# A change to a kernel

A Trainium2 kernel in raw Bass. Each change is traced through the code before it is run; then its result is given, and at the end why.

## The inputs

From the reference program:

~~~python
D_MODEL = 1024
BATCH = 1
SEQ = 256
DEPTH = 1
N_ATTN_HEADS = 8
SUB_HEAD_DIM = 64
V_HEAD_DIM = 2 * SUB_HEAD_DIM
ATTN_WIDTH = N_ATTN_HEADS * V_HEAD_DIM
ROPE_THETA = 10000.0
Q_BLOCK = 128
LAMBDA_BASE = 0.8
LAMBDA_AMP = 0.6
LAMBDA_RATE = 0.3
LRU_WIDTH = 1024
LRU_BLOCKS = 8
LRU_BLOCK_DIM = LRU_WIDTH // LRU_BLOCKS
CONV_WIDTH = 4
CONV_PAD_LEFT = (CONV_WIDTH - 1) // 2
CONV_PAD_RIGHT = CONV_WIDTH - 1 - CONV_PAD_LEFT
LRU_C = 8.0
N_DIRECTIONS = 2
N_GATED_BRANCHES = 2
PROJ_WIDTH = 3 * ATTN_WIDTH + 2 * LRU_WIDTH + N_GATED_BRANCHES * D_MODEL
SPLIT_POINTS = (ATTN_WIDTH, 2 * ATTN_WIDTH, 3 * ATTN_WIDTH,
                3 * ATTN_WIDTH + LRU_WIDTH, 3 * ATTN_WIDTH + 2 * LRU_WIDTH)
N_GROUPS = 4
EXPERTS_PER_GROUP = 4
N_EXPERTS = N_GROUPS * EXPERTS_PER_GROUP
TOP_K_IN_GROUP = 2
EXPERT_HIDDEN = 512
TOKEN_BLOCK = 128
RMS_EPS = 1e-6
DEPTH_2 = 2
HEAD_DIM = 64
N_HEADS = 4
BRANCH_WIDTH = N_HEADS * HEAD_DIM
N_BRANCHES = 4
MLA_Q_RANK = 192
MLA_V_DIM = 64
def setup_inputs(seed=0):
    out = dict(first_inputs(seed))
    for name, value in second_inputs(seed + 1).items():
        if name != "x":
            out[name + "_2"] = value
    return out
def setup_inputs(seed=0):
    import zlib
    import numpy as np
    out = dict(_drawn_inputs(seed))
    spreads = {}
    factors = {'q_norm_gain': 4.316,
     'k_norm_gain': 2.798,
     'lambda_k2': 5.161,
     'lru_ba': 8.0,
     'lru_bi': 5.261,
     'b_group_router': 4.428,
     'b_expert_router': 3.267,
     'mla_q_norm_2': 8.0,
     'mla_kv_norm_2': 8.0,
     'nsa_pos_2': 4.771,
     'nsa_b1_2': 8.0,
     'nsa_b2_2': 8.0,
     'b_merge_2': 8.0}
    for name, (base, spread) in spreads.items():
        noise = np.random.default_rng([zlib.crc32(name.encode()), seed]).standard_normal(out[name].shape)
        drawn = base * np.exp(spread * noise) if base else spread * noise
        out[name] = __import__('jax').numpy.asarray(drawn.astype(out[name].dtype))
    for name, factor in factors.items():
        out[name] = (out[name] * factor).astype(out[name].dtype)
    return out
~~~

## The kernel

This version passes the check below. Parts that the changes do not touch are left out, as marked.

~~~python
import math
from contextlib import ExitStack
import numpy as np
import concourse.bass as bass
from concourse import mybir
P = 128
SEQ = 256
NT = SEQ // P
D = 1024
NC = D // P
PROJ = 7168
HEADS = 8
SUB = 64
VD = 2 * SUB
# ... lines 15 to 22 left out
HD = 64
# ... lines 24 to 33 left out
DENSE, SPARSE, MEDIUM = 3, 12, 4
# ... lines 35 to 48 left out
    at, table = 0, {}
# ... lines 50 to 60 left out
    def __init__(self, eng, sem, base=0):
        self.eng, self.sem, self.base, self.n = eng, sem, base, 0
# ... lines 63 to 69 left out
def two_blocks(nc, w, out, dbg=None):
# ... lines 71 to 73 left out
    with ctx:
        def sb(name, shape, dt=f32):
            return ctx.enter_context(nc.sbuf_tensor(name, shape, dt))
        def sem(name):
            return ctx.enter_context(nc.semaphore(name))
        RAW_SLOTS, MORE_RAW, SPLIT_SLOTS = 4, (9, 10, 5, 6), 2
        raw = sb("weights_raw", [P, RAW_SLOTS, SLOT])
        whi = sb("weights_high", [P, SPLIT_SLOTS, SLOT], f32r)
        wlo = sb("weights_low", [P, SPLIT_SLOTS, SLOT], f32r)
        act_hi = sb("act_high", [P, NC, SEQ], f32r)
        act_lo = sb("act_low", [P, NC, SEQ], f32r)
        with nc.sbuf_tensor("mid_scratch", [P, 2 * SLOT], f32) as mid_scratch:
            pass
        mid_hi = sb("mid_high", [P, NC, SEQ], f32r)
        mid_lo = sb("mid_low", [P, NC, SEQ], f32r)
        x_tm = sb("x_tokens", [P, NT, D])
        par = sb("params", [P, N_PARAMS])
        tiny = sb("tiny", [P, 264])
        layer_par = sb("layer_params", [P, N_LAYER_PARAMS])
# ... lines 93 to 98 stand in the diff
            def over(name, n, dt=f32r):
                return overlay.enter_context(nc.sbuf_tensor(name, [P, n], dt))
            over("moe_scratch", 3 * SLOT, f32)
            whi_third, wlo_third = over("weights_high_third", SLOT), over("weights_low_third", SLOT)
            xn_hi, xn_lo = (over(name, SLOT)[:, :].rearrange("p (t n) -> p t n", t=NT) for name in ("xn_high", "xn_low"))
            picked = [[over(f"picked_{half}{b}", SLOT)[:, :].rearrange("p (c t) -> p c t", c=NC)
                       for half in ("high", "low")] for b in range(2)]
        with ExitStack() as overlay:
# ... lines 107 to 112 stand in the diff
        def fm(n):
            return slot(n).rearrange("p (c t) -> p c t", c=NC)
        def tm(n):
            return slot(n).rearrange("p (t n) -> p t n", t=NT)
        def prm(name, a=0, b=None):
            at, n = PARAMS[name]
            return par[:, at + a:at + (n if b is None else b)]
        def lpar(name, a=0, b=None):
            at, n = LAYER_PARAMS[name]
            return layer_par[:, at + a:at + (n if b is None else b)]
        def bank(b, n=1):
            return psum[:, b * 512:(b + n) * 512]
        ident = prm("ident")
# ... lines 126 to 134 left out
        tile_used = sem("tile_used")
# ... lines 136 to 141 left out
        x_rows = sem("x_rows_complete")
        out_rows = sem("first_rows_out")
# ... lines 144 to 146 left out
        src_ready = sem("turn_source")
# ... lines 148 to 208 left out
        ordered = sem("experts_ordered")
        one_hot = sem("one_hot")
        gathered = sem("gathered")
# ... lines 212 to 217 stand in the diff
        s_turn = sem("sparse_turned")
        s_hi = sem("sparse_hidden_high")
        s_lo = sem("sparse_hidden_low")
        s_out = sem("sparse_out")
# ... lines 222 to 226 left out
        def k_major(m, k0, c0, n=512):
            return m[k0:k0 + 512, c0:c0 + n].rearrange("(k p) n -> p k n", p=P)
# ... lines 229 to 236 left out
        T_LRUO = len(tiles)
# ... lines 238 to 243 left out
        T_MOE = len(tiles)
        tiles += [(None, 512)] * (6 * EXPERTS)
        T_LAYERS = len(tiles)
# ... lines 247 to 260 left out
        SMALL_AT, at = [], T_MOE + 32
# ... lines 262 to 277 left out
        def half_at(part, n):
            return slice(1024 * part, 1024 * part + 2 * n)
        def chunk_at(k, n):
            at = 1024 * (k // 2) + k % 2 * n
            return slice(at, at + n)
# ... lines 283 to 285 left out
        def halves_of(n, r=0):
            return 2 * n + r * 2
        def split_halves(n, r=0):
            return halves_of(n - sum(i < n for i in PLAIN), r)
        def load_tile(sp, i, r=0, source=None):
            before = i - RAW_SLOTS if r else max(earlier_in_slot(i), default=None)
            if before in PLAIN:
                sp.wait_ge(tile_used, halves_of(before + 1))
# ... lines 294 to 300 stand in the diff
        def high(act, i, r=0, parts=(0, 1)):
            n = tiles[i][1]
            raw_landed(act, i, r)
            for part in parts:
                cols = slice(2 * n * part, 2 * n * part + 2 * n)
                if i >= SPLIT_SLOTS:
                    act.wait_ge(tile_used, halves_of(before_in_ring(i), r) + part + 1)
                nc.scalar.activation(hi_tile(i)[:, half_at(part, n)], raw_tile(i, n)[:, cols], ACT.Copy)\
                    .then_inc(hi_ready, 1)
        def low(dve, i, r=0, parts=(0, 1)):
            n = tiles[i][1]
            for part in parts:
                cols = slice(2 * n * part, 2 * n * part + 2 * n)
                dve.wait_ge(hi_ready, split_halves(i, r) + part + 1)
                dve.tensor_tensor(lo_tile(i)[:, half_at(part, n)], raw_tile(i, n)[:, cols],
                                  hi_tile(i)[:, half_at(part, n)].bitcast(f32), ALU.subtract).then_inc(lo_ready, 1)
# ... lines 317 to 320 left out
        xn = tm(11)
# ... lines 322 to 324 left out
        def norm_act(act, k, t):
            nc.scalar.activation(tm(5)[:, t, :], x_tm[:, t, :], ACT.Square, accum_out=n_ss[:, t:t + 1])\
# ... lines 327 to 334 left out
        def norm_dve(dve, k, t):
            scale_dve(dve, k, t)
            dve.tensor_scalar(xn[:, t, :], x_tm[:, t, :], n_rs[:, t:t + 1], None, ALU.mult).then_inc(src_ready, 1)
        def rows_bank(c, t):
            return bank(4 + 2 * t + c // 4)[:, c % 4 * P:(c % 4 + 1) * P]
        def turn_rows_pe(pe, k, src, t):
            pe.wait_ge(src_ready, 2 * k + t + 1)
# ... lines 342 to 366 left out
        def turn_late_pe(pe, k, src, t):
            pe.wait_ge(src_ready, 2 * k + t + 1)
# ... lines 369 to 390 left out
        def passes(a_hi, a_lo, i):
            whole_hi, whole_lo = hi_tile(i), lo_tile(i)
            return ((a_hi, whole_hi), (a_hi, whole_lo), (a_lo, whole_hi))
# ... lines 394 to 396 left out
        def half_used(last, k):
            if k % 2:
                last.then_inc(tile_used, 1)
        def block_start(pe, g, rb=0):
            if g >= 2:
                pe.wait_ge(block_free[g % 2], g // 2 + rb)
        def token_tile(pe, i, g, h, a_hi, a_lo, r=0, rb=0, halves=2, k0=0, k1=4):
            n = tiles[i][1]
            if h == 0 and k0 == 0:
                block_start(pe, g, rb)
            for k in range(k0, k1):
                half_ready(pe, i, k, r)
                for t in range(NT):
                    for q, (a, b) in enumerate(passes(a_hi, a_lo, i)):
                        last = pe.matmul(pair(g)[:, t * 512:t * 512 + n], a[:, 4 * h + k, t * P:(t + 1) * P],
# ... lines 412 to 420 stand in the diff
                return pe.matmul(pair(g)[:, t * 512:t * 512 + n], a[:, c0 + 4 * h + k, t * P:(t + 1) * P],
                                 b[:, chunk_at(k, n)], start=(h == 0 and k == 0 and q == 0),
                                 stop=(h == halves - 1 and k == 3 and q == 2))
            if turn is None:
                for k in range(4):
                    if t == 0:
                        half_ready(pe, i, k, r)
                    for q in range(3):
                        last = one(k, q)
                    if t == NT - 1:
                        half_used(last, k)
                return last
            pe.wait_ge(turned_hi, 4 * turn + 2 * t + h + 1)
            for k in range(4):
                if t == 0:
                    half_ready(pe, i, k, r)
                for q in range(2):
                    one(k, q)
            pe.wait_ge(turned_lo, 4 * turn + 2 * t + h + 1)
            for k in range(4):
                last = one(k, 2)
                if t == NT - 1:
                    half_used(last, k)
            return last
        def first_feature_tile(pe, i, g, a_hi, a_lo, turn):
# ... lines 446 to 454 left out
            for k in range(4):
                if k % 2 == 0:
                    pe.wait_ge(turned_hi, 4 * turn + k // 2 + 1)
                half_ready(pe, i, k)
                some(k, (0, 1))
            for k in range(4):
                if k % 2 == 0:
                    pe.wait_ge(turned_lo, 4 * turn + k // 2 + 1)
# ... lines 463 to 465 left out
        def feature_tile(pe, i, g, h, a_hi, a_lo, r=0, rb=0, k0=0, k1=4):
# ... lines 467 to 502 left out
        def out_tiles(pe, i0, g0, a_hi, a_lo, merged_split, r=0, rb=0):
# ... lines 504 to 507 left out
            for t in range(NT):
                for j in range(2):
                    last = token_rows(pe, i0 + 2 + j, g0 + j, 1, t, a_hi, a_lo, r, rb)
                if t == 0:
                    last.then_inc(out_rows, 1)
        def add_rows(dve, t):
# ... lines 514 to 516 left out
            last.then_inc(x_rows, 1)
        def free_both(dve, count):
            dve.wait_ge(x_rows, count)
            for p in range(2):
                dve.nop().then_inc(block_free[p], 1)
        def first_pe(pe):
# ... lines 523 to 549 left out
            def fill(n):
                for _ in range(n):
# ... lines 552 to 554 left out
                    a_hi, a_lo = (act_hi, act_lo) if i < T_LRUO else (mid_hi, mid_lo)
# ... lines 556 to 569 left out
            def scores(g):
# ... lines 571 to 575 left out
                for hh in range(2):
                    for c in range(2):
                        rows = slice(c * SUB, (c + 1) * SUB)
# ... lines 579 to 620 left out
        def first_act(act):
# ... lines 622 to 634 left out
            def read_block(g):
                act.wait_ge(tile_used, halves_of(2 * g + 2))
# ... lines 637 to 771 left out
        def first_dve(dve):
# ... lines 773 to 941 left out
            def head_scale(t):
# ... lines 943 to 946 left out
                rows = o_tm[:, t, :].rearrange("p (m n) -> p m n", n=VD)
                dve.tensor_tensor(rows, rows, bc(rsq[:, sums], [P, 8, VD]), ALU.mult).then_inc(src_ready, 1)
# ... lines 949 to 991 left out
            dve.wait_ge(out_rows, 1)
            add_rows(dve, 0)
            dve.wait_ge(x_rows, 1)
            norm_dve(dve, 1, 0)
            lows(2)
            dve.wait_ge(tile_used, halves_of(T_OUT + 4))
# ... lines 998 to 1000 left out
        def gate_product(dve, g):
            dve.wait_ge(tile_used, halves_of(2 * g + 2))
# ... lines 1003 to 1034 left out
        place_rank = slot(1)[:, 64:64 + NT * EXPERTS].rearrange("p (t r) -> p t r", t=NT)
        second_rank = slot(1)[:, 96:96 + NT * EXPERTS].rearrange("p (t r) -> p t r", t=NT)
        along, across = slot(1)[:, 128:256], slot(1)[:, 256:257]
        tie_row, row_of = slot(1)[:, 257:273], slot(1)[:, 273:275]
# ... lines 1039 to 1044 stand in the diff
        one_hots = [m[:, 4:6, :] for m in (mid_hi, mid_lo)]
        y_stage = [tm(11)[:, b, :] for b in range(2)]
        def gate_at(i):
            return M0 + 6 if i == 0 else M0 + 4 + 6 * i if i < MEDIUM else SMALL_AT[i - MEDIUM]
# ... lines 1049 to 1057 left out
        def slots_of(i):
            return slice(i % 2 * P, i % 2 * P + P) if i < MEDIUM else slice(i % 4 * 64, i % 4 * 64 + 64)
        def members(q):
            return range(2 * q, 2 * q + 2) if q < 2 else range(4 * q - 4, 4 * q)
        DENSE_TILES = [(d, part, h) for d, part in ((1, "g"), (1, "u"), (1, "d"), (2, "g"), (2, "u"), (3, "g"), (3, "u"),
                                                    (2, "d"), (3, "d")) for h in range(2)]
        DENSE_AT = dict(zip(DENSE_TILES, [M0 + 28, M0 + 29, *AMID, *range(M0 + 92, M0 + 96)]))
        AMID_TILES = [[DENSE_TILES[2 + AMID.index(n)] for n in range(a + 4, a + 6 - j % 2)] for j, a in enumerate(SMALL_AT)]
        D_GATE, D_UP, D_DOWN = ([[M0 + 2 * z, M0 + 2 * z + 1]] + [[DENSE_AT[d, part, h] for h in range(2)]
                                                                  for d in range(1, DENSE + 1)]
# ... lines 1068 to 1072 left out
        def up_tile_by_rows(pe, i, g):
# ... lines 1074 to 1082 left out
            last.then_inc(tile_used, 2)
        def down_tile(pe, i, g, c0=0, halves=False, k0=0, k1=4):
# ... lines 1085 to 1103 left out
        def small_tile(pe, i, out, stationary, first, final):
# ... lines 1105 to 1111 left out
            last.then_inc(tile_used, 2)
# ... lines 1113 to 1116 left out
        def small_gate_up(pe, i):
            q = group_of(i)
            for m, (out, at) in enumerate(((SMALL_GATE, gate_at(i)), (SMALL_UP, up_at(i)))):
                for h in range(2):
                    if i % 4 == 0 and m == 0:
                        pe.wait_ge(picked_hi, 4 * q + 2 + 2 * h)
                    small_tile(pe, at + h, out, lambda k: picked_plain[q - 2][:, 4 * h + k, slots_of(i)], h == 0, h == 1)
        def turn_small(pe, i):
            pe.wait_ge(s_hid, i + 1)
            for c in range(2):
                last = pe.transpose(SMALL_TURNED[:, c * P:(c + 1) * P], hid_n[:, c * P:(c + 1) * P], ident)
            last.then_inc(s_turn, 1)
        def small_down(pe, i):
# ... lines 1130 to 1137 left out
            for k in range(4):
                at = P * (k % 2) + 64 * (k // 2)
                for n, tile in enumerate(tiles_n):
                    last = pe.matmul(small_out_bank(i)[64 * n:64 * n + 64, :], hidT_n[:, at:at + 64],
                                     raw_tile(tile)[:, 512 * k:512 * k + 512], start=(k == 0), stop=(k == 3),
                                     tile_position=(0, 64 * n), skip_group_check=True)
# ... lines 1144 to 1150 stand in the diff
            if n >= 10:
                pe.wait_ge(picked_hi, n - 1)
            elif n >= 2:
# ... lines 1154 to 1174 stand in the diff
            if q == 0:
                return pe.matmul(bank(7)[:, 128 + 40 * t:168 + 40 * t], act_hi[:, k, cols], router_w[:, k, :, :],
                                 start=(n == 0), stop=False, skip_group_check=True)
            return pe.matmul(bank(7)[:, 128 + 40 * t:148 + 40 * t], act_lo[:, k, cols], router_w[:, k, 0, :],
                             start=False, stop=(k == NC - 1), skip_group_check=True)
        def first_routed_tile(pe, i, g, turn):
            block_start(pe, g)
            def some(k, s, q, start=False):
                a, b = passes(act_hi, act_lo, i)[q]
                return pe.matmul(pair(g)[:, s * SEQ:(s + 1) * SEQ], b[:, k * 512 + s * P:k * 512 + (s + 1) * P],
                                 a[:, k, :], start=start, stop=False, skip_group_check=True)
            for k in range(4):
                if k % 2 == 0:
                    pe.wait_ge(turned_hi, 4 * turn + k // 2 + 1)
# ... lines 1189 to 1193 left out
            pe.wait_ge(turned_hi, 4 * turn + 4)
            pe.wait_ge(turned_lo, 4 * turn + 4)
# ... lines 1196 to 1236 left out
        def moe_pe(pe):
# ... lines 1238 to 1259 left out
            for i in range(MEDIUM):
                q, cols = group_of(i), slots_of(i)
                after = (1, None, 2, 3)[i]
# ... lines 1263 to 1269 left out
                if after:
                    gather_chunk(pe, after, 0)
# ... lines 1272 to 1276 left out
                if after:
                    gather_chunk(pe, after, 1)
                if i:
                    pe.wait_ge(s_hid, i)
                item_tile(pe, up_at(i), bank(1), 0, *picked[q % 2], cols, True, False)
                if after:
                    gather_chunk(pe, after, 2)
# ... lines 1284 to 1289 stand in the diff
            pe.wait_ge(s_hid, MEDIUM)
            dense_tile(1, "g", 0)
            turn_hidden(pe, MEDIUM - 1)
            dense_tile(1, "g", 1)
# ... lines 1294 to 1303 left out
            for h in range(2):
                dense_tile(DENSE - 1, "d", h)
            pe.wait_ge(hid_lo, DENSE + 2)
            for t in range(NT):
                for n in range(2):
                    last = token_rows(pe, D_DOWN[DENSE][n], DB_DOWN[DENSE] + n, 0, t, mid_hi, mid_lo, halves=1,
                                      c0=hidden_at(DENSE))
                if t == 0:
                    last.then_inc(out_rows, 1)
        def dense_silu(act, d):
            g = DB_GATE[d]
            act.wait_ge(tile_used, halves_of(D_GATE[d][1] + 1))
# ... lines 1316 to 1320 left out
        def dense_high(act, d):
            g = DB_UP[d]
            act.wait_ge(block_free[g % 2], g // 2 + 1)
            c0 = hidden_at(d)
            nc.scalar.activation(mid_hi[:, c0:c0 + 4, :], hid.rearrange("p (k t) -> p k t", k=4), ACT.Copy)\
                .then_inc(hid_hi, 1)
        def first_hidden_high(act, half):
# ... lines 1328 to 1331 left out
            rows = slice(2 * half, 2 * half + 2)
            nc.scalar.activation(mid_hi[:, rows, :], hid.rearrange("p (k t) -> p k t", k=4)[:, rows, :], ACT.Copy)\
                .then_inc(hid_hi, 1)
        def pick_high(act, n):
            q, c = n // 4, n % 4
            to = picked[q][0] if q < 2 else picked_plain[q - 2]
            act.wait_ge(gathered, n + 1)
# ... lines 1339 to 1342 left out
        def item_silu(act, i):
            act.wait_ge(tile_used, halves_of(gate_at(i) + 2))
# ... lines 1345 to 1347 left out
        def item_high(act, i):
            act.wait_ge(s_turn, i + 1)
            if i:
                act.wait_ge(tile_used, halves_of(down_at(i - 1) + 2))
            nc.scalar.activation(mid_hi[:, 0:4, 0:P], bank(4).rearrange("p (k t) -> p k t", k=4), ACT.Copy)\
                .then_inc(s_hi, 1)
        def item_out(act, i, n):
            act.wait_ge(tile_used, halves_of(down_at(i) + n + 1))
            if i >= 2 and n == 0:
                act.wait_ge(scattered[i % 2], 16 * (i // 2))
            nc.scalar.activation(y_stage[i % 2][:, 512 * n:512 * n + 512], bank(2 + n), ACT.Copy).then_inc(s_out, 1)
        def small_silu(act, i):
            act.wait_ge(tile_used, halves_of(gate_at(i) + 2))
            act.wait_ge(s_hid, i)
            nc.scalar.activation(silu_n, SMALL_GATE, ACT.Silu).then_inc(s_silu, 1)
        def small_turned(act, i):
            act.wait_ge(s_turn, i + 1)
            if i > MEDIUM:
                act.wait_ge(tile_used, halves_of(down_at(i - 1) + 2))
            nc.scalar.activation(hidT_n, SMALL_TURNED, ACT.Copy).then_inc(s_hi, 1)
        def small_out(act, i):
            act.wait_ge(tile_used, halves_of(down_at(i) + 2))
            act.wait_ge(scattered[i % 2], 16 * (i // 2))
            nc.scalar.activation(y_stage[i % 2][:, 0:512], small_out_bank(i), ACT.Copy).then_inc(s_out, 2)
        def moe_act(act):
            roots_ready(act)
            for t in range(NT):
                act.wait_ge(x_rows, 1 + t)
# ... lines 1376 to 1381 left out
            turn_act(act, 2, act_hi, G2)
            high(act, M0 + 2)
            act.wait_ge(src_ready, 6)
            nc.scalar.activation(xn_hi, xn, ACT.Copy).then_inc(xn_split, 1)
# ... lines 1386 to 1404 left out
            for i in range(MEDIUM):
                after = (1, None, 2, 3)[i]
# ... lines 1407 to 1438 left out
        def dense_hidden(dve, d):
            g, g_gate = DB_UP[d], DB_GATE[d]
            dve.wait_ge(tile_used, halves_of(D_UP[d][1] + 1))
# ... lines 1442 to 1446 left out
            c0 = hidden_at(d)
            dve.tensor_tensor(mid_lo[:, c0:c0 + 4, :], hid.rearrange("p (k t) -> p k t", k=4),
                              mid_hi[:, c0:c0 + 4, :].bitcast(f32), ALU.subtract).then_inc(hid_lo, 1)
        def first_hidden(dve, half):
            g, cols = DB_UP[0], slice(512 * half, 512 * half + 512)
            if half:
                dve.wait_ge(tile_used, halves_of(D_UP[0][1] + 1))
# ... lines 1454 to 1458 left out
        def first_hidden_low(dve, half):
            dve.wait_ge(hid_hi, half + 1)
            rows = slice(2 * half, 2 * half + 2)
            dve.tensor_tensor(mid_lo[:, rows, :], hid.rearrange("p (k t) -> p k t", k=4)[:, rows, :],
                              mid_hi[:, rows, :].bitcast(f32), ALU.subtract).then_inc(hid_lo, 1)
        def dense_add(dve, d, n, before):
            g = DB_DOWN[d] + n
            dve.wait_ge(tile_used, halves_of(D_DOWN[d][n] + 1))
# ... lines 1467 to 1583 left out
        def pick_tokens(dve, q):
            if q >= 2:
                dve.wait_ge(place_mm, q - 1)
            for t in range(NT):
                for i in members(q):
                    cols = slots_of(i)
                    last = dve.tensor_scalar(one_hots[q % 2][:, t, cols], along[:, 0:cols.stop - cols.start],
                                             place_rank[:, t, DENSE + i:DENSE + i + 1], None, ALU.is_equal)
            last.then_inc(one_hot, 1)
# ... lines 1593 to 1600 left out
        def pair_places(dve, own, q):
            these = members(q)
            k = len(these)
            sums, at = scratch(2 * k), scratch(k)
            dve.wait_ge(place_mm, q + 1)
            own.done(dve.tensor_copy(sums, bank(7)[:, 64 + 2 * these[0]:64 + 2 * these[0] + 2 * k]))
            own.wait()
            two = sums.rearrange("p (j z) -> p j z", z=2)
            own.done(dve.scalar_tensor_tensor(at, two[:, :, 1], -4.0 * SEQ, two[:, :, 0], ALU.mult, ALU.add))
            own.wait()
            to = place_i[:, these[0]:these[0] + k]
# ... lines 1612 to 1617 stand in the diff
            dve.wait_ge(s_silu, i + 1)
            dve.wait_ge(s_turn, i)
            dve.tensor_tensor(hid_n, SMALL_UP, silu_n, ALU.mult).then_inc(s_hid, 1)
        def item_hidden(dve, i):
            dve.wait_ge(tile_used, halves_of(up_at(i) + 2))
# ... lines 1623 to 1630 left out
        def add_pairs(dve, own, t):
            dve.wait_ge(rows_in[t], 16)
            for z in range(2):
                own.done(dve.scalar_tensor_tensor(x_tm[:, t, :], pair_rows[:, t, z, :], w_top[z][:, t:t + 1],
                                                  x_tm[:, t, :], ALU.mult, ALU.add))
                own.wait()
        def moe_dve(dve, own):
            norm_dve(dve, 1, 1)
            low(dve, M0 + 1)
# ... lines 1640 to 1649 left out
            dve.tensor_tensor(xn_lo, xn, xn_hi.bitcast(f32), ALU.subtract).then_inc(xn_split, 1)
# ... lines 1651 to 1668 left out
            low(dve, M0 + 6)
# ... lines 1670 to 1672 left out
            low(dve, M0 + 7)
# ... lines 1674 to 1676 left out
            low(dve, M0 + 8)
# ... lines 1678 to 1680 left out
            pair_places(dve, own, 0)
            for i in range(MEDIUM):
                after = (1, None, 2, 3)[i]
                for n in range(6 if i else 4):
                    low(dve, gate_at(i) + n + 3)
                    if after and n < 4:
                        if after < 2:
                            pick_low(dve, 4 * after + n)
                    if n == 1 and i:
                        item_low(dve, i - 1)
                    if n == 2 and i in (1, 2):
# ... lines 1692 to 1699 stand in the diff
                beside, *more = AMID_TILES[i - MEDIUM]
                low(dve, DENSE_AT[beside])
                small_hidden(dve, i)
                for tile in more:
                    low(dve, DENSE_AT[tile])
                if i == SPARSE - 1:
                    low(dve, M0 + 92)
# ... lines 1707 to 1711 left out
            low(dve, M0 + 93)
            low(dve, M0 + 94)
            for h in range(2):
# ... lines 1715 to 1733 stand in the diff
        def moe_sp(sp):
            wg, wu, wd = (w[n][0] for n in ("w_expert_gate", "w_expert_up", "w_expert_down"))
            def gate_up(m, at, e):
                for h in range(2):
                    load_tile(sp, at + h, 0, (expert_source(m, e, 512 * h, 0), 512))
            def down(at, e):
                for h in range(2):
                    load_tile(sp, at + h, 0, (expert_source(wd, e, 0, 512 * h), 512))
            def dense_load(tile, e):
# ... lines 1743 to 1745 left out
                load_tile(sp, DENSE_AT[tile], 0, (source, 512))
            gate_up(wg, D_GATE[0][0], 0)
            gate_up(wu, D_UP[0][0], 0)
            down(D_DOWN[0][0], 0)
            sp.wait_ge(ordered, 1)
            def expert(r):
                return sp.value_load(order_i[0:1, r:r + 1], min_val=0, max_val=EXPERTS - 1)
            before = None
            for i in range(MEDIUM):
                e = expert(DENSE + i)
# ... lines 1756 to 1764 left out
            for i in range(MEDIUM, SPARSE):
                e = expert(DENSE + i)
# ... lines 1767 to 1782 left out
        def moe_pool(pool):
            pool.wait_ge(merged_ready, 2)
            pool.iota(along, [[1, P]], base=0, channel_multiplier=0, allow_small_or_imprecise_dtypes=True)
            pool.iota(across, [[0, 1]], base=0, channel_multiplier=1, allow_small_or_imprecise_dtypes=True)
            pool.iota(row_of, [[2 * P, NT]], base=0, channel_multiplier=2, allow_small_or_imprecise_dtypes=True)
            pool.iota(tie_row, [[-1, EXPERTS]], base=EXPERTS - 1, channel_multiplier=0,
# ... lines 1789 to 1796 stand in the diff
                    to, rows, n = pairs[:, :], y_stage[i % 2], 2 * SEQ
                else:
                    to, rows, n = pairs[:, :].rearrange("r (h n) -> (r h) n", h=2), y_stage[i % 2][:, 0:512], 4 * SEQ
                pool.indirect_dma_start(to, bass.IndirectOffsetOnAxis(ap=place_i[:, i:i + 1], axis=0), rows, None,
                                        bounds_check=n - 1, oob_is_err=False).then_inc(scattered[i % 2], 16)
# ... lines 1802 to 1806 left out
        L_TILES, L_BLOCKS = 40, 26
# ... lines 1808 to 1811 left out
        TB, BB = T_LAYERS, T_MOE // 2 + 16
# ... lines 1813 to 1816 left out
        KINDS = ["A", "D", "B", "cmp", "slc", "win"]
# ... lines 1818 to 1853 left out
        STACKED = ("A", "D")
# ... lines 1855 to 1865 left out
        def values_of(kind, kt, h):
# ... lines 1867 to 1870 left out
            at = {"A": AV + HD * h, "D": DV + HD * h, "slc": CVS, "win": CVW}[kind]
            return proj[:, kt, at:at + HD]
        def score_bank(kind, t):
            return pair(BB + D_SCORES) if (kind, t) == ("D", 1) else bank(4, 2)
        def layer_pe(pe, l):
            r, rb = l * L_TILES, l * (L_BLOCKS // 2)
            k = l * 2 + 3
# ... lines 1878 to 1884 stand in the diff
                pe.wait_ge(block_free[(BB + g) % 2], (BB + g) // 2 + 1 + rb)
            def filler(i, k0=0, k1=4):
                if i < W_GATE:
                    token_tile(pe, TB + i, BB + i // 2, i % 2, act_hi, act_lo, r, rb, k0=k0, k1=k1)
                else:
                    n = G.index(i)
                    feature_tile(pe, TB + i, BB + B_GATE + n // 2, n % 2, act_hi, act_lo, r, rb, k0, k1)
            def turn_heads(b, srcs, width):
                for h, src in enumerate(srcs):
                    for t in range(NT):
                        last = pe.transpose(bank(b)[0:width, h * SEQ + t * P:h * SEQ + (t + 1) * P], src(t), ident)
# ... lines 1896 to 1898 left out
            def prepare(kind):
                if kind in ("A", "D"):
# ... lines 1901 to 1952 left out
                elif kind == "cmp":
# ... lines 1954 to 1962 left out
                    for part in range(4):
# ... lines 1964 to 1973 left out
                        last.then_inc(tile_used, 1)
                    filler(G[9], 0, 2)
                    pe.wait_ge(prep_act, 11 + l * 13)
                    pe.transpose(bank(5)[:, 0:P], hid_tm, ident).then_inc(prep_pe, 1)
# ... lines 1978 to 1985 left out
            def scores(g):
# ... lines 1987 to 1989 left out
                if kind in STACKED:
                    for p in range(2):
                        for z in range(2):
                            rows, h = slice(z * HD, (z + 1) * HD), 2 * z + p
# ... lines 1994 to 2055 left out
            for half in range(2):
                for br in range(4):
# ... lines 2058 to 2071 left out
                    last.then_inc(tile_used, 1)
            out_tiles(pe, TB + W_OUT, BB + B_LOUT, act_hi, act_lo, lambda h: pe.wait_ge(mid_lo_ready, 2 * l + 4 + h), r, rb)
        def layer_act(act, l):
            own = Own(act, l_act_own, l * OWN_ACT)
            r, rb = l * L_TILES, l * (L_BLOCKS // 2)
# ... lines 2077 to 2079 left out
            def evict(g):
                n = tiles[TB + 2 * g][1]
                j = COLUMN_BLOCKS[g]
                act.wait_ge(tile_used, halves_of(TB + 2 * g + 2, r))
                src = pair(BB + g).rearrange("p (t n) -> p t n", t=NT)[:, :, 0:n]
                nc.scalar.activation(proj[:, :, 512 * j:512 * j + n], src, ACT.Copy)\
                    .then_inc(block_free[(BB + g) % 2], 1)
            def evicted(g):
                act.wait_ge(block_free[(BB + g) % 2], (BB + g) // 2 + 1 + rb)
# ... lines 2089 to 2091 left out
            def feed_gate(n):
                feed(gate_tile(n))
                if n % 2:
                    g = BB + B_GATE + n // 2
                    act.wait_ge(tile_used, halves_of(TB + gate_tile(n) + 1, r))
# ... lines 2097 to 2102 left out
            act.wait_ge(x_rows, 3 + 2 * l)
# ... lines 2104 to 2108 left out
            act.wait_ge(x_rows, 4 + 2 * l)
# ... lines 2110 to 2138 left out
            def prepare(kind):
# ... lines 2140 to 2171 left out
                elif kind == "cmp":
# ... lines 2173 to 2179 left out
                    act.wait_ge(tile_used, halves_of(TB + W_CMP + 2, r))
# ... lines 2181 to 2274 left out
            def merged_high(half):
                act.wait_ge(merged_ready, 2 * l + 3 + half)
                cs4 = slice(4 * half, 4 * half + 4)
                nc.scalar.activation(act_hi[:, cs4, :], fm(0)[:, cs4, :], ACT.Copy, scale=0.5).then_inc(mid_hi_ready, 1)
# ... lines 2279 to 2289 left out
        def layer_dve(dve, l):
            own = Own(dve, l_dve_own, l * OWN_DVE)
            r, rb = l * L_TILES, l * (L_BLOCKS // 2)
# ... lines 2293 to 2396 left out
            def arguments(g, kind, t, steps=(0, 1)):
# ... lines 2398 to 2403 left out
                if kind == "D":
# ... lines 2405 to 2418 left out
                    if t:
                        dve.nop().then_inc(block_free[(BB + D_SCORES) % 2], 1)
# ... lines 2421 to 2552 left out
            dve.nop().then_inc(src_ready, 2)
            turn_dve(dve, k + 1, mid_hi, mid_lo, HALF, (2, 3))
            for half in range(2):
                g = BB + B_BRANCH - 2 + half
                dve.wait_ge(block_free[g % 2], g // 2 + 1 + rb)
# ... lines 2558 to 2562 left out
            def add_parts(half):
                g = BB + B_BRANCH + 4 * half + 3
                m = merged_part(half, 0)
                dve.wait_ge(block_free[g % 2], g // 2 + 1 + rb)
# ... lines 2567 to 2570 left out
            for half in range(2):
                for br in range(4):
                    g = BB + B_BRANCH + 4 * half + br
                    gate = gates[:, 2048 * br + 1024 * half:2048 * br + 1024 * half + 1024]
                    dve.wait_ge(tile_used, halves_of(TB + branch_tile(half, br), r) + br % 2 + 1)
# ... lines 2576 to 2589 left out
            dve.wait_ge(out_rows, 3 + l)
            add_rows(dve, 0)
            dve.wait_ge(x_rows, 5 + 2 * l)
# ... lines 2593 to 2597 left out
            dve.wait_ge(tile_used, halves_of(TB + W_OUT + 4, r))
# ... lines 2599 to 2607 left out
        def layer_pool(pool, l):
            rb = l * (L_BLOCKS // 2)
            for half in range(2):
                for br in (1, 2):
                    g = BB + B_BRANCH + 4 * half + br
                    pool.wait_ge(block_free[g % 2], g // 2 + 1 + rb)
                pool.tensor_tensor(merged_part(half, 1), merged_part(half, 1), merged_part(half, 2), ALU.add)\
                    .then_inc(branch_added, 1)
        def layer_sp(sp, l):
# ... lines 2617 to 2634 left out
            for half in range(2):
                for br in (0, 2):
                    rows = one("w_branch_2")[:, br:br + 2, :, 512 * half:512 * half + 512]
# ... lines 2638 to 2642 left out
        def last_act(act):
            roots_ready(act)
            for t in range(NT):
                act.wait_ge(x_rows, 3 + 2 * LAYERS + t)
# ... lines 2647 to 2652 left out
        def last_sp(sp):
            for t in range(NT):
                sp.wait_ge(out_ready, t + 1)
                sp.dma_start(out[0][t * P:(t + 1) * P, :], xn[:, t, :]).then_inc(stored, 16)
            sp.wait_ge(stored, 16 * NT)
        @block.sync
        def _(sp):
            for t in range(NT):
                sp.dma_start(x_tm[:, t, :], w["x"][0][t * P:(t + 1) * P, :]).then_inc(x_in[t], 16)
# ... lines 2662 to 2668 left out
        def _(pool):
            pool.wait_ge(lo_ready, halves_of(2))
# ... lines 2671 to 2676 left out
            for l in range(LAYERS):
# ... lines 2678 to 2683 left out
                pool.dma_start(ukv, w["mla_w_ukv_2"][bass.ds(l, 1)].rearrange(flat)).then_inc(layer_in, 16)
# ... lines 2685 to 2741 left out
def pack(inputs):
    cols = lambda a: np.ascontiguousarray(np.asarray(a).reshape(-1, P).T)
    rows = lambda a: np.tile(np.asarray(a).reshape(1, -1), (P, 1))
# ... lines 2745 to 2764 left out
    return np.ascontiguousarray(np.concatenate(parts, axis=1), dtype=np.float32)
def pack_layer(i, l):
    cols = lambda a: np.ascontiguousarray(np.asarray(a).reshape(-1, P).T)
    rows = lambda a: np.tile(np.asarray(a).reshape(1, -1), (P, 1))
# ... lines 2769 to 2789 left out
    arrays.update(params=pack(inputs), masks=masks(), cmp_masks=cmp_masks(),
                  final_gain=np.tile(np.asarray(inputs["final_norm_g_2"]).reshape(1, -1), (P, 1)))
# ... lines 2792 to 2797 left out
~~~

## The check

Each version is built for the chip and then run in the instruction-level simulator with its race detector on. The run must end, and the outputs must be finite and agree with the reference within bounds. A version can fail by a data race, a semaphore race, a deadlock, NaN or inf, wrong values, a read of memory that it has not written, or a refusal by the build. The simulator fills memory that was never written with NaN and refuses most reads of bytes that still belong to an earlier tile.

## Change 1, to the kernel above

~~~diff
--- before.py
+++ after.py
@@ -93,6 +93,7 @@
         extra = sb("extra", [P, 240])
         order_i = sb("expert_order", [P, EXPERTS], mybir.dt.int32)
         place_i = sb("pair_places", [P, SPARSE], mybir.dt.int32)
+        fetch_i = sb("fetched_pairs", [P, 4], mybir.dt.int32)
         with nc.sbuf_tensor("arena", [P, 12 * SLOT], f32) as arena:
             pass
         with ExitStack() as overlay:
@@ -107,6 +108,7 @@
             over("moe_scratch_again", 7 * SLOT, f32)
             pair_rows = over("pair_rows", 2 * SLOT, f32)[:, :].rearrange("p (t z n) -> p t z n", t=NT, z=2)
         pairs = nc.dram_tensor("pairs", (2 * SEQ, D), f32, kind="Internal").ap()
+        pair_inputs = nc.dram_tensor("pair_inputs", (2 * SEQ, D), f32, kind="Internal").ap()
         psum = ctx.enter_context(nc.psum_tensor("psum", [P, 8 * 512], f32))
         def slot(n, k=1):
             return arena[:, n * SLOT:(n + k) * SLOT]
@@ -212,6 +214,10 @@
         picked_hi = sem("picked_high")
         picked_lo = sem("picked_low")
         place_mm = sem("place_products")
+        inputs_out = sem("pair_inputs_stored")
+        fetch_at = sem("fetch_places")
+        rows_clear = sem("fetched_rows_clear")
+        fetched = [sem(f"fetched{n}") for n in range(4)]
         placed = sem("places_ready")
         s_silu = sem("sparse_silu")
         s_hid = sem("sparse_hidden")
@@ -294,7 +300,7 @@
             elif before is not None:
                 sp.wait_ge(lo_ready, split_halves(before + 1, r))
             elif i >= RAW_SLOTS:
-                sp.wait_ge(place_mm, 4)
+                sp.wait_ge(gathered, 16)
             src, n = source or tiles[i]
             sp.dma_start(raw_tile(i, n).rearrange("p (k n) -> p k n", k=src.shape[1]), src)\
                 .then_inc(raw_ready[raw_slot(i)], 16)
@@ -412,9 +418,11 @@
                                          b[:, chunk_at(k, n)], start=(h == 0 and k == 0 and q == 0),
                                          stop=(h == halves - 1 and k == 3 and q == 2))
                 half_used(last, k)
-        def token_rows(pe, i, g, h, t, a_hi, a_lo, r=0, rb=0, halves=2, c0=0, turn=None):
+        def token_rows(pe, i, g, h, t, a_hi, a_lo, r=0, rb=0, halves=2, c0=0, turn=None, rows=None):
             n = tiles[i][1]
-            if h == 0 and t == 0:
+            if h == 0 and rows is not None:
+                pe.wait_ge(x_rows, rows + t)
+            elif h == 0 and t == 0:
                 block_start(pe, g, rb)
             def one(k, q):
                 a, b = passes(a_hi, a_lo, i)[q]
@@ -1039,6 +1047,7 @@
         half_row = slot(1)[:, 275:276]
         silu_n, hid_n, hidT_n = (slot(1)[:, a:a + 256] for a in (512, 768, 1024))
         picked_plain = [fm(7), fm(8)]
+        fetched_rows = [tm(5), tm(6)]
         below, ones = mid_hi[:, 6, 0:P], mid_hi[:, 6, P:2 * P]
         sel_r = mid_lo[:, 6, 0:NT * EXPERTS].rearrange("p (t e) -> p t e", t=NT)
         rows_r = mid_lo[:, 6, 32:32 + 2 * NT * EXPERTS].rearrange("p (t r z) -> p t r z", t=NT, z=2)
@@ -1144,7 +1153,7 @@
             last.then_inc(tile_used, 4)
         def gather_chunk(pe, q, c):
             n = 4 * q + c
-            if c == 0:
+            if q < 2 and c == 0:
                 pe.wait_ge(one_hot, q + 1)
             if n == 0:
                 pe.wait_ge(xn_split, 2)
@@ -1154,21 +1163,32 @@
                 pe.wait_ge(picked_lo, n - 1)
             for f in range(2):
                 fb = 2 * c + f
+                if q >= 2:
+                    for z in range(2):
+                        if n % 4 == 0 and f == 0:
+                            pe.wait_ge(fetched[2 * q - 4 + z], 16)
+                        last = pe.transpose(bank(5 + n % 2)[:, f * SEQ + z * P:f * SEQ + (z + 1) * P],
+                                            fetched_rows[q - 2][:, z, fb * P:(fb + 1) * P], ident)
+                    continue
                 for t in range(NT):
                     for z, part in enumerate((xn_hi, xn_lo)):
                         last = pe.matmul(bank(5 + n % 2)[:, f * SEQ:(f + 1) * SEQ], part[:, t, fb * P:(fb + 1) * P],
                                          one_hots[q % 2][:, t, :], start=(t == 0 and z == 0), stop=(t == 1 and z == 1))
             last.then_inc(gathered, 1)
-            if c == 3:
-                for i in members(q):
-                    n = slots_of(i).stop - slots_of(i).start
-                    for at in range(0, P, n):
-                        for t in range(NT):
-                            last = pe.matmul(bank(7)[at:at + n, 64 + 2 * i:66 + 2 * i],
-                                             one_hots[q % 2][:, t, slots_of(i)].bitcast(f32),
-                                             rows_r[:, t, DENSE + i, :].bitcast(f32), start=(t == 0), stop=(t == 1),
-                                             tile_position=(0, at))
-                last.then_inc(place_mm, 1)
+            if q < 2 and c == 3:
+                place_products(pe, q)
+        def place_products(pe, q):
+            if q >= 2:
+                pe.wait_ge(one_hot, q + 1)
+            for i in members(q):
+                n = slots_of(i).stop - slots_of(i).start
+                for at in range(0, P, n):
+                    for t in range(NT):
+                        last = pe.matmul(bank(7)[at:at + n, 64 + 2 * i:66 + 2 * i],
+                                         one_hots[q % 2][:, t, slots_of(i)].bitcast(f32),
+                                         rows_r[:, t, DENSE + i, :].bitcast(f32), start=(t == 0), stop=(t == 1),
+                                         tile_position=(0, at))
+            last.then_inc(place_mm, 1)
         def router_product(pe, n, q):
             t, k = n % 2, n // 2
             cols = slice(t * P, (t + 1) * P)
@@ -1284,6 +1304,8 @@
                 item_tile(pe, up_at(i) + 1, bank(1), 4, *picked[q % 2], cols, False, True)
                 if after:
                     gather_chunk(pe, after, 3)
+                if i in (1, 2):
+                    place_products(pe, i + 1)
                 if i:
                     item_down(pe, i - 1)
             pe.wait_ge(s_silu, MEDIUM)
@@ -1612,6 +1634,10 @@
             if q < 2:
                 dve.tensor_scalar(to, at, 4.0 * SEQ, None, ALU.add).then_inc(placed, 1)
             else:
+                for j in range(k):
+                    part, z = slice(64 * (j % 2), 64 * (j % 2) + 64), 2 * q - 4 + j // 2
+                    last = dve.tensor_scalar(fetch_i[part, z:z + 1], at[part, j:j + 1], 4.0 * SEQ, None, ALU.add)
+                last.then_inc(fetch_at, 1)
                 dve.tensor_scalar(to, at, 2.0, half_row, ALU.mult, ALU.add).then_inc(placed, 1)
         def small_hidden(dve, i):
             dve.wait_ge(tile_used, halves_of(up_at(i) + 2))
@@ -1692,8 +1718,10 @@
                         pick_tokens(dve, i + 1)
                     if n == 3:
                         item_hidden(dve, i)
-                        if after:
-                            pair_places(dve, own, after)
+                        if after == 1:
+                            pair_places(dve, own, 1)
+                    if n == 4 and i in (1, 2):
+                        pair_places(dve, own, i + 1)
             low(dve, M0 + 31)
             item_low(dve, MEDIUM - 1)
             for i in range(MEDIUM, SPARSE):
@@ -1715,19 +1743,19 @@
                 dense_add(dve, 2, h, DB_DOWN[2] if h else DB_DOWN[1] + 1)
             low(dve, M0 + 95)
             dve.wait_ge(block_free[(DB_DOWN[DENSE - 1] + 1) % 2], (DB_DOWN[DENSE - 1] + 1) // 2 + 1)
-            for t in range(NT):
-                add_pairs(dve, own, t)
-                if t:
-                    dve.wait_ge(tile_used, halves_of(D_DOWN[DENSE][1] + 1))
-                else:
-                    dve.wait_ge(out_rows, 2)
+            def last_sums(t):
                 for n in range(2):
                     o, xs = rows_out(n, t)
                     last = dve.scalar_tensor_tensor(xs, o, cs_rank[:, t, DENSE - 1:DENSE], xs, ALU.mult, ALU.add)
                 last.then_inc(x_rows, 1)
-                if t == 0:
-                    norm_dve(dve, 2, 0)
-                    low(dve, TB)
+            add_pairs(dve, own, 0)
+            dve.wait_ge(out_rows, 2)
+            last_sums(0)
+            add_pairs(dve, own, 1)
+            norm_dve(dve, 2, 0)
+            dve.wait_ge(tile_used, halves_of(D_DOWN[DENSE][1] + 1))
+            last_sums(1)
+            low(dve, TB)
             free_both(dve, 4)
         def expert_source(m, e, k0, c0):
             return m[bass.ds(e, 1)][:, k0:k0 + 512, c0:c0 + 512].rearrange("o (k p) n -> p (o k) n", p=P)
@@ -1789,8 +1817,23 @@
                       allow_small_or_imprecise_dtypes=True).then_inc(counting, 1)
             pool.wait_ge(counting, 1)
             pool.memset(tie_row[:, 0:1], -2.0 * EXPERTS * SEQ).then_inc(counting, 1)
+            pool.wait_ge(src_ready, 6)
+            for z in range(2):
+                for t in range(NT):
+                    pool.dma_start(pair_inputs[t * SEQ:(t + 1) * SEQ, :].rearrange("(p z) n -> p z n", z=2)[:, z, :], xn[:, t, :])\
+                        .then_inc(inputs_out, 16)
             pool.wait_ge(zeroed, 64)
             for i in range(SPARSE):
+                if i < 2:
+                    pool.wait_ge(inputs_out, 64)
+                    pool.wait_ge(gathered, 8)
+                    pool.wait_ge(fetch_at, i + 1)
+                    pool.memset(fetched_rows[i], 0.0).then_inc(rows_clear, 1)
+                    pool.wait_ge(rows_clear, i + 1)
+                    for z in range(2):
+                        pool.indirect_dma_start(fetched_rows[i][:, z, :], None, pair_inputs[:, :],
+                                                bass.IndirectOffsetOnAxis(ap=fetch_i[:, 2 * i + z:2 * i + z + 1], axis=0),
+                                                bounds_check=2 * SEQ - 1, oob_is_err=False).then_inc(fetched[2 * i + z], 16)
                 pool.wait_ge(s_out, 2 * i + 2)
                 pool.wait_ge(placed, group_of(i) + 1)
                 if i < MEDIUM:
@@ -1878,7 +1921,7 @@
             for t in range(NT):
                 turn_rows_pe(pe, k, xn, t)
                 for i in range(2):
-                    token_rows(pe, TB + i, BB, i, t, act_hi, act_lo, r, rb, turn=k)
+                    token_rows(pe, TB + i, BB, i, t, act_hi, act_lo, r, rb, turn=k, rows=3 + 2 * l)
             for i in range(2, EARLY_A):
                 token_tile(pe, TB + i, BB + i // 2, i % 2, act_hi, act_lo, r, rb)
             def evicted(g):
~~~

### Trace

1. The hunks, in order.
- `fetch_i`: new int32 [128,4] in SBUF, 16 bytes per partition. `pair_inputs`: new DRAM tensor (512,1024).
- Seven new semaphores: `inputs_out`, `fetch_at`, `rows_clear`, `fetched[0..3]`.
- `load_tile`: the first fill of an extra raw slot waits `gathered` 16 instead of `place_mm` 4.
- `token_rows`: new `rows`; it replaces `block_start` with a wait on `x_rows`.
- `fetched_rows = [tm(5), tm(6)]`, arena slots 5 and 6.
- `gather_chunk`: q = 2, 3 become transposes of fetched rows into banks 5 and 6; the place products (bank 7) move to `place_products`.
- `moe_pe`: `place_products(pe, i + 1)` for i = 1, 2.
- `pair_places`: fills `fetch_i`, increments `fetch_at`. Its calls for q = 2, 3 move to i = 1, 2 at n == 4.
- `moe_dve` tail: reordered sums, norm and `low(dve, TB)`.
- `moe_pool`: four stores of `xn` to `pair_inputs`, then for i < 2 a memset and two indirect loads.
- `layer_pe`: passes `rows=3 + 2 * l`.

2. Indices. `row_of` is `[[2 * P, NT]]` with channel multiplier 2, so token t*128+p has base row 256t+2p. The stores rearrange rows t*256.. as `(p z)`, so row 256t+2p+z holds that token's `xn`, for both z. A present pair gives a place in 0..511. An absent one gives 0 + 4*SEQ = 1024, above `bounds_check=2 * SEQ - 1`, and is skipped over the memset zeros. For q=2, j=0..3 write partitions 0-63 or 64-127 of columns 0,0,1,1; q=3 writes columns 2,2,3,3. All of `fetch_i` is written. `at[64:128, j]` exists because `place_products` loops `at` over 0 and 64 when n=64. Item j has slots 64j, which is half z=j//2 and partition 64*(j%2). The transpose writes column f*256+z*128, so the layout matches.

3. Does the moved place chain deadlock? At PE i=1 `place_products(2)` waits `one_hot` 3, set by `pick_tokens(2)` at DVE i=1, n=2. By then DVE has run `low` on M0+13, 14, 15. With three split slots these need tiles up to M0+12 used, which PE has passed (gates 10, 11, ups 12, 13). `pair_places(2)` follows `low(M0+17)`, needing tile 14, part of down(0); PE reaches down(0) after the products. Then `fetch_at` is 1, Pool fetches, and PE i=2 meets `fetched[0]` and `fetched[1]`. Likewise q=3: `one_hot` 4 at i=2, n=2; `fetch_at` 2 at n=4; the fetch precedes use at i=3. Pool's step i=1 also sits behind `s_out` 2 and `placed` 1, both due from item 0. No cycle appears in these lines.

4. Can bank 7 be written while DVE reads it? `place_products(3)` waits `one_hot` 4, and DVE reaches that after `pair_places(2)`, whose copy ends with `own.wait()`. `place_products(2)` waits `one_hot` 3, after `pair_places(1)`. For the overwritten one-hots, `pick_tokens` keeps `dve.wait_ge(place_mm, q - 1)`: 1 for q=2 and 2 for q=3. Closed.

5. Slots 5 and 6. The overlay puts three scratch slots and two third-slot tiles first, then `xn_hi` at 5 and `xn_lo` at 6. Their last PE readers are gathers q=0 and q=1, chunks 0..7, so `pool.wait_ge(gathered, 8)` covers the memset. `rows_clear` orders memset before load, and `fetched` 16 orders load before transpose. `MORE_RAW` = (9,10,5,6) reuses these slots and `picked[1]`: chunk 15 is issued after item 3's last up tile, and the Trainium skill says matmuls complete in program order. `gathered` 16 is therefore late enough.

6. The relaxed `block_start`. For l=0, `x_rows` 3 follows `last_sums(0)`, which has read rows t=0 of both output blocks; 4 follows t=1. `pair(g)` puts t at its own 512 columns, one bank. Can `evict(0)`'s increment now precede the `free_both` nop? It waits for tiles TB and TB+1, and the printed MoE tail runs only `low(TB)` before `free_both`. The place of `low(TB+1)` is left out, so this stays a lesser doubt. In the tail, `norm_dve(2,0)` follows `x_rows` 3, and both `add_pairs` calls keep `rows_in`.

7. The new read of `xn`. Pool waits `src_ready` 6 and issues four `pool.dma_start(pair_inputs..., xn[:, t, :])`. `xn = tm(11)`, and `y_stage = [tm(11)[:, b, :] for b in range(2)]` is the same slot. The read at t=0 covers exactly `y_stage[0]`. Who waits for those reads before ACT overwrites it? `inputs_out` has one waiter, `pool.wait_ge(inputs_out, 64)`.

8. Follow Pool's result outward. After that wait Pool signals others only by `fetched` and `scattered`; `rows_clear` is its own. `fetched[0]` is first awaited by PE in `gather_chunk(pe, 2, 0)`, at i=2. The first overwrite of `y_stage[0]` is `item_out(act, 0, n)`. Its waits are `tile_used` at `halves_of(down_at(0) + n + 1)`; the `scattered` wait exists only for i >= 2. PE issues down(0) at the end of i=1, before any wait on `fetched`. `place_products(2)` before it waits only `one_hot`, a DVE increment, and no printed DVE wait involves `inputs_out`. So none of the waits printed in `item_out(0)` orders the DMA read before ACT's write.

9. Could the ACT program close it? Only if `item_out(0, 0)` stands after a `pick_high` with n >= 8, which waits `gathered` 9 and so inherits `fetched`. The ACT loop body is left out. In the tile order, down(0) is M0+14 and M0+15, tiles that the split ring recycles in steps n=4 and 5 of i=1, so an eviction there fits but is not proved. Earlier readers of `xn` were engines covered by `xn_split`; the DMA read is new and has no such cover. The Trainium skill's DMA page says a DMA's data is known to be moved only at its full completion count, so early issue does not help.

10. `item_out(1)` writes `y_stage[1]` after down(1), which PE issues at i=2 after the fetched chunks. That write is ordered through `fetched`, leaving item 0 as the exposed case.

11. Weighing. Indices, zero fill, waits for the fetch, bank 7 and the slot reuse close. The strongest fault is the store's read of `xn[:, 0, :]` against ACT's write of `y_stage[0]`, unordered by every printed wait; only unseen ACT order could rescue it. The `block_free` doubt ranks below. The forecast is a data race in SBUF.

Verdict before the run: it fails with a data race (chance of passing: 38 in 100).

### Result

The version failed with a data race.

~~~text
RaceCondition: Single-core race (core 0)
WRITE(arena) without proper synchronization with prior op READ(arena) that updates pair_inputs_stored to 48, but this WRITE only waited on pair_inputs_stored >= 0. The prior op is SDMA packets on SWDGE queue 0 (qPoolDynamic) engines 0,1,2,3,4,5,6,7,8,9,10,11,12,13,14,15 (#8 on engine 0).
Prior Instruction I-850 :  PL DMACopy out=[dt.float32@pair_inputs_set+1024:[[2048, 128], [1, 1024]]] in=[dt.float32@arena_set+22528:[[24576, 128], [1, 1024]]] queue=qPoolDynamic mode=Copy oob_is_err=True cce_op=AluOpType.bypass single_packet=False ant_dge_precooked=False  update:S[pair_inputs_stored]+=16
Current Instruction I-11651 : ACT Activation wait:S[tile_used]>=110 out=[dt.float32@arena_set+22528:[[24576, 128], [1, 512]]] in=[dt.float32@psum_set+1024:[[4096, 128], [1, 512]], 0, 1, 0] func=ActivationFunctionType.Copy  update:S[sparse_out]++1
~~~

## Trying a fix

Steps 7 to 9 found this fault. I-850 is one of Pool's stores reading `xn[:, 0, :]` at arena offset 22528, and it takes `inputs_out` to 48; I-11651 is `item_out` writing `y_stage[0]` there, waiting for `tile_used` 110 alone. ACT needs all four completions, 64.

~~~diff
--- before.py
+++ after.py
@@ -1376,4 +1376,6 @@
         def item_out(act, i, n):
             act.wait_ge(tile_used, halves_of(down_at(i) + n + 1))
+            if i == 0 and n == 0:
+                act.wait_ge(inputs_out, 64)
             if i >= 2 and n == 0:
                 act.wait_ge(scattered[i % 2], 16 * (i // 2))
~~~

The wait for 64 places every store's read of both halves of `xn` before ACT's first write into the slot; item 1's write follows on the same engine. Pool issues the stores after `src_ready` 6 and before its waits on `zeroed`, `fetch_at` and `s_out`, so no cycle appears. A later fault may still be hidden, in the left-out order of `low(TB + 1)` and the `block_free` counts or in the fetched rows' values; that keeps the chance below certainty. Chance of passing: 77 in 100.

The patched version passed the check.

The run confirms that the patched version passes the simulator's check; it was not run on a chip. The patch cures the fault, because ACT's first write into the slot now follows all four stores. It gives up only the overlap of item 0's first output copy, and of ACT's work after it, with stores still in flight, the two at t=1 included, since they share one count. All parts of the change are kept.

## Why change 1 failed

A store to DRAM may still be reading its on-chip source until its completion count is full, as the Trainium skill's DMA page has it; an engine that writes that memory later has to be ordered after those reads, as by a wait for that count, under whichever name it writes. Before the change no DMA read `xn` here, and DVE's `xn_lo` read was covered by `xn_split`, which PE awaits in its first gather chunk. On a chip a late store could send expert output into `pair_inputs`; whether timing would let that happen was not run.

The trace in hindsight. Steps 7 and 8 decided it: the stored `xn` shares its slot with `y_stage`, and down(0) precedes PE's first wait on `fetched`. The "only" in step 8 holds for the printed lines of `moe_pool`; in `layer_pool` Pool also increments `branch_added`, too late to order item 0. Step 9 left the ACT loop open, and the message closes it: ACT had not waited for the stores. Its "Only if" was too narrow: an earlier ACT wait for a `tile_used` count that PE reaches after chunk 8 would have ordered the write as well. Its tile M0+14 fits the message with M0 = 40. Step 10 also holds, since down(1) comes after chunk 8. Step 6's doubt about `block_free` is in lines that the patched version keeps; the simulator raised nothing there, which leaves the chip open.

To carry over. When a change adds a DMA that reads an on-chip buffer, list every other name for that slot and check that an engine that writes it next is ordered after the DMA's reads, as by a wait, directly or through another engine, for the DMA's full completion count.
